# Uneven column split of the last down-projection tile and its final norm, with size-named scratch tags in the norm helper

A Trainium2 kernel in Tile, reviewed for correctness before it was run.

## The reference

~~~python
import jax, jax.numpy as jnp
from jax import lax
import numpy as np
D_MODEL = 1024
BATCH = 1
SEQ = 512
DEPTH = 1
CHUNK = 64
N_META = 16
META_PAD = CHUNK - N_META
Q_BLOCK = 128
FOX_HEADS = 8
FOX_HEAD_DIM = 64
FOX_WIDTH = FOX_HEADS * FOX_HEAD_DIM
GDN_HEADS = 8
GDN_HEAD_DIM = 64
GDN_WIDTH = GDN_HEADS * GDN_HEAD_DIM
GDN_CONV = 4
D_FF = 2816
FFN_CONV = 3
IN_SPLITS = (3 * FOX_WIDTH, FOX_HEADS, 3 * GDN_WIDTH, GDN_WIDTH, GDN_HEADS, GDN_HEADS, 2 * D_MODEL)
IN_WIDTH = 3 * FOX_WIDTH + FOX_HEADS + 4 * GDN_WIDTH + 2 * GDN_HEADS + 2 * D_MODEL
RMS_EPS = 1e-6
NEG_INF = -1e30
kernel_name = "hybrid_fox_gdn_convffn_meta"
def rms_norm(x, gain):
    xf = x.astype(jnp.float32)
    y = xf * lax.rsqrt(jnp.mean(xf * xf, axis=-1, keepdims=True) + RMS_EPS)
    return (y * gain.astype(jnp.float32)).astype(x.dtype)
def l2_norm(x):
    return x * lax.rsqrt(jnp.sum(x * x, axis=-1, keepdims=True) + RMS_EPS)
def causal_dwconv(x, w, b=None):
    k_width, ch = w.shape
    y = lax.conv_general_dilated(
        x, w[:, None, :].astype(x.dtype), window_strides=(1,), padding=[(k_width - 1, 0)],
        dimension_numbers=('NWC', 'WIO', 'NWC'), feature_group_count=ch)
    if b is not None:
        y = y + b.astype(x.dtype)
    return y
def split_cols(a, sizes):
    idx = []
    acc = 0
    for s in sizes[:-1]:
        acc += s
        idx.append(acc)
    return jnp.split(a, idx, axis=-1)
def forgetting_attention(q, k, v, log_f):
    bn, seq_len, heads, dh = q.shape
    lp = -(-seq_len // Q_BLOCK) * Q_BLOCK
    pad = lp - seq_len
    q, k, v = [jnp.pad(a, ((0, 0), (0, pad), (0, 0), (0, 0))) for a in (q, k, v)]
    c = jnp.cumsum(jnp.pad(log_f, ((0, 0), (0, pad), (0, 0))), axis=1).transpose(0, 2, 1)
    nblk = lp // Q_BLOCK
    qb = q.reshape(bn, nblk, Q_BLOCK, heads, dh).transpose(1, 0, 3, 2, 4)
    cb = c.reshape(bn, heads, nblk, Q_BLOCK).transpose(2, 0, 1, 3)
    kpos = jnp.arange(lp)
    scale = dh ** -0.5
    def block(args):
        q_i, c_i, i = args
        s = jnp.einsum('bhqd,bkhd->bhqk', q_i, k, preferred_element_type=jnp.float32) * scale
        s = s + c_i[..., None] - c[:, :, None, :]
        qpos = i * Q_BLOCK + jnp.arange(Q_BLOCK)
        s = jnp.where(kpos[None, :] <= qpos[:, None], s, NEG_INF)
        p = jax.nn.softmax(s, axis=-1).astype(v.dtype)
        return jnp.einsum('bhqk,bkhd->bqhd', p, v)
    o = lax.map(block, (qb, cb, jnp.arange(nblk)))
    return o.transpose(1, 0, 2, 3, 4).reshape(bn, lp, heads * dh)[:, :seq_len]
def gated_delta_rule(q, k, v, beta, g):
    bn, seq_len, heads, dk = q.shape
    dv = v.shape[-1]
    q = l2_norm(q.astype(jnp.float32)) * (dk ** -0.5)
    k = l2_norm(k.astype(jnp.float32))
    v = v.astype(jnp.float32)
    total = META_PAD + seq_len
    back = (-total) % CHUNK
    total = total + back
    n_chunks = total // CHUNK
    pad4 = ((0, 0), (META_PAD, back), (0, 0), (0, 0))
    pad3 = ((0, 0), (META_PAD, back), (0, 0))
    q, k, v = [jnp.pad(a, pad4).reshape(bn, n_chunks, CHUNK, heads, -1).transpose(0, 3, 1, 2, 4)
               for a in (q, k, v)]
    beta, g = [jnp.pad(a, pad3).reshape(bn, n_chunks, CHUNK, heads).transpose(0, 3, 1, 2)
               for a in (beta, g)]
    gc = jnp.cumsum(g, axis=-1)
    tril = jnp.tril(jnp.ones((CHUNK, CHUNK), dtype=bool))
    strict = jnp.tril(jnp.ones((CHUNK, CHUNK), dtype=bool), -1)
    decay = jnp.exp(jnp.where(tril, gc[..., :, None] - gc[..., None, :], NEG_INF))
    kb = k * beta[..., None]
    vb = v * beta[..., None]
    lmat = jnp.where(strict, jnp.einsum('bhncd,bhnsd->bhncs', kb, k) * decay, 0.0)
    eye = jnp.eye(CHUNK, dtype=jnp.float32)
    rhs = jnp.concatenate([vb, kb * jnp.exp(gc)[..., None]], axis=-1)
    sol = lax.linalg.triangular_solve(lmat + eye, rhs, left_side=True, lower=True, unit_diagonal=True)
    value, k_cumdecay = sol[..., :dv], sol[..., dv:]
    attn_intra = jnp.einsum('bhncd,bhnsd->bhncs', q, k) * decay
    q_dec = q * jnp.exp(gc)[..., None]
    k_tail = k * jnp.exp(gc[..., -1:] - gc)[..., None]
    chunk_decay = jnp.exp(gc[..., -1])
    def step(state, xs):
        value_n, kcd_n, attn_n, qd_n, kt_n, cd_n = xs
        v_new = value_n - jnp.einsum('bhcd,bhdv->bhcv', kcd_n, state)
        o_n = jnp.einsum('bhcd,bhdv->bhcv', qd_n, state) + jnp.einsum('bhcs,bhsv->bhcv', attn_n, v_new)
        state = state * cd_n[..., None, None] + jnp.einsum('bhcd,bhcv->bhdv', kt_n, v_new)
        return state, o_n
    xs = tuple(jnp.moveaxis(a, 2, 0) for a in (value, k_cumdecay, attn_intra, q_dec, k_tail, chunk_decay))
    state0 = jnp.zeros((bn, heads, dk, dv), jnp.float32)
    _, o = lax.scan(step, state0, xs)
    o = o.transpose(1, 0, 3, 2, 4).reshape(bn, total, heads, dv)
    return o[:, META_PAD:META_PAD + seq_len]
def hybrid_mixer(h, w_in, fgt_bias, gdn_conv_w, gdn_a_log, gdn_dt_bias, gdn_norm_w, gate_bias,
                 w_branch_fox, w_branch_gdn, w_out):
    bn, seq_len, _ = h.shape
    proj = h @ w_in.astype(h.dtype)
    fox_qkv, fox_f, gdn_qkv, gdn_z, gdn_b, gdn_a, gates = split_cols(proj, IN_SPLITS)
    fox_qkv = fox_qkv.reshape(bn, seq_len, 3, FOX_HEADS, FOX_HEAD_DIM)
    log_f = jax.nn.log_sigmoid(fox_f.astype(jnp.float32) + fgt_bias.astype(jnp.float32))
    o_fox = forgetting_attention(fox_qkv[:, :, 0], fox_qkv[:, :, 1], fox_qkv[:, :, 2], log_f)
    gdn_qkv = jax.nn.silu(causal_dwconv(gdn_qkv, gdn_conv_w))
    gdn_qkv = gdn_qkv.reshape(bn, seq_len, 3, GDN_HEADS, GDN_HEAD_DIM)
    beta = jax.nn.sigmoid(gdn_b.astype(jnp.float32))
    g = -jnp.exp(gdn_a_log.astype(jnp.float32)) * jax.nn.softplus(
        gdn_a.astype(jnp.float32) + gdn_dt_bias.astype(jnp.float32))
    o_gdn = gated_delta_rule(gdn_qkv[:, :, 0], gdn_qkv[:, :, 1], gdn_qkv[:, :, 2], beta, g)
    z = gdn_z.reshape(bn, seq_len, GDN_HEADS, GDN_HEAD_DIM).astype(jnp.float32)
    o_gdn = (rms_norm(o_gdn, gdn_norm_w) * jax.nn.silu(z)).astype(h.dtype).reshape(bn, seq_len, GDN_WIDTH)
    y_fox = o_fox @ w_branch_fox.astype(h.dtype)
    y_gdn = o_gdn @ w_branch_gdn.astype(h.dtype)
    gate = jax.nn.sigmoid(gates.astype(jnp.float32) + gate_bias.astype(jnp.float32)).astype(h.dtype)
    g_fox, g_gdn = gate[..., :D_MODEL], gate[..., D_MODEL:]
    return (g_fox * y_fox + g_gdn * y_gdn) @ w_out.astype(h.dtype)
def conv_ffn(h, w_up, conv_w, conv_b, w_down):
    u = causal_dwconv(h @ w_up.astype(h.dtype), conv_w, conv_b)
    gate, up = u[..., :D_FF], u[..., D_FF:]
    return (jax.nn.silu(gate) * up) @ w_down.astype(h.dtype)
def setup_inputs(seed: int = 0) -> dict:
    key = jax.random.key(seed)
    ks = jax.random.split(key, 20)
    f32 = jnp.float32
    def nrm(k, shape, scale):
        return jax.random.normal(k, shape, f32) * scale
    dt = jnp.exp(jax.random.uniform(ks[5], (DEPTH, GDN_HEADS), f32, np.log(1e-3), np.log(1e-1)))
    return {
        "x": nrm(ks[0], (BATCH, SEQ, D_MODEL), 1.0),
        "meta_tokens": nrm(ks[1], (N_META, D_MODEL), 1.0),
        "w_in": nrm(ks[2], (DEPTH, D_MODEL, IN_WIDTH), D_MODEL ** -0.5),
        "fgt_bias": 2.0 + nrm(ks[3], (DEPTH, FOX_HEADS), 0.5),
        "gdn_conv_w": nrm(ks[4], (DEPTH, GDN_CONV, 3 * GDN_WIDTH), GDN_CONV ** -0.5),
        "gdn_a_log": jnp.log(jax.random.uniform(ks[6], (DEPTH, GDN_HEADS), f32, 1.0, 16.0)),
        "gdn_dt_bias": dt + jnp.log(-jnp.expm1(-dt)),
        "gdn_norm_w": 1.0 + nrm(ks[7], (DEPTH, GDN_HEAD_DIM), 0.01),
        "gate_bias": nrm(ks[8], (DEPTH, 2 * D_MODEL), 0.01),
        "w_branch_fox": nrm(ks[9], (DEPTH, FOX_WIDTH, D_MODEL), FOX_WIDTH ** -0.5),
        "w_branch_gdn": nrm(ks[10], (DEPTH, GDN_WIDTH, D_MODEL), GDN_WIDTH ** -0.5),
        "w_out": nrm(ks[11], (DEPTH, D_MODEL, D_MODEL), D_MODEL ** -0.5),
        "norm_mix_w": 1.0 + nrm(ks[12], (DEPTH, D_MODEL), 0.01),
        "norm_ffn_w": 1.0 + nrm(ks[13], (DEPTH, D_MODEL), 0.01),
        "ffn_w_up": nrm(ks[14], (DEPTH, D_MODEL, 2 * D_FF), D_MODEL ** -0.5),
        "ffn_conv_w": nrm(ks[15], (DEPTH, FFN_CONV, 2 * D_FF), FFN_CONV ** -0.5),
        "ffn_conv_b": nrm(ks[16], (DEPTH, 2 * D_FF), 0.01),
        "ffn_w_down": nrm(ks[17], (DEPTH, D_FF, D_MODEL), D_FF ** -0.5),
        "norm_final_w": 1.0 + nrm(ks[18], (D_MODEL,), 0.01),
    }
def reference(x, meta_tokens, w_in, fgt_bias, gdn_conv_w, gdn_a_log, gdn_dt_bias, gdn_norm_w,
              gate_bias, w_branch_fox, w_branch_gdn, w_out, norm_mix_w, norm_ffn_w, ffn_w_up,
              ffn_conv_w, ffn_conv_b, ffn_w_down, norm_final_w):
    bn = x.shape[0]
    meta = jnp.broadcast_to(meta_tokens[None].astype(x.dtype), (bn, N_META, D_MODEL))
    h = jnp.concatenate([meta, x], axis=1)
    for layer in range(DEPTH):
        h = h + hybrid_mixer(rms_norm(h, norm_mix_w[layer]), w_in[layer], fgt_bias[layer],
                             gdn_conv_w[layer], gdn_a_log[layer], gdn_dt_bias[layer],
                             gdn_norm_w[layer], gate_bias[layer], w_branch_fox[layer],
                             w_branch_gdn[layer], w_out[layer])
        h = h + conv_ffn(rms_norm(h, norm_ffn_w[layer]), ffn_w_up[layer], ffn_conv_w[layer],
                         ffn_conv_b[layer], ffn_w_down[layer])
    return rms_norm(h, norm_final_w)[:, N_META:]
_first_inputs = setup_inputs
def setup_inputs(seed=0):
    import zlib
    import numpy as np
    out = dict(_first_inputs(seed))
    spreads = {}
    factors = {'gdn_norm_w': 8.0,
     'gate_bias': 8.0,
     'norm_mix_w': 7.61,
     'norm_ffn_w': 7.585,
     'ffn_conv_b': 7.949,
     'norm_final_w': 5.798}
    for name, (base, spread) in spreads.items():
        noise = np.random.default_rng([zlib.crc32(name.encode()), seed]).standard_normal(out[name].shape)
        drawn = base * np.exp(spread * noise) if base else spread * noise
        out[name] = __import__('jax').numpy.asarray(drawn.astype(out[name].dtype))
    for name, factor in factors.items():
        out[name] = (out[name] * factor).astype(out[name].dtype)
    return out
_narrow_inputs = setup_inputs
def setup_inputs(seed=0):
    out = dict(_narrow_inputs(seed))
    wider = {'gdn_norm_w': 4.96,
     'gate_bias': 4.43,
     'norm_ffn_w': 5.23,
     'ffn_conv_b': 5.05,
     'norm_final_w': 6.51}
    for name, times in wider.items():
        mean = out[name].mean()
        out[name] = (mean + times * (out[name] - mean)).astype(out[name].dtype)
    return out
_drawn_inputs = setup_inputs
def setup_inputs(seed=0):
    import zlib
    import numpy as np
    out = dict(_drawn_inputs(seed))
    spreads = {}
    factors = {}
    for name, (base, spread) in spreads.items():
        noise = np.random.default_rng([zlib.crc32(name.encode()), seed]).standard_normal(out[name].shape)
        drawn = base * np.exp(spread * noise) if base else spread * noise
        out[name] = __import__('jax').numpy.asarray(drawn.astype(out[name].dtype))
    for name, factor in factors.items():
        out[name] = (out[name] * factor).astype(out[name].dtype)
    return out
~~~

## The kernel before

This version passed the check below.

Parts that the change does not touch are left out, as marked.

~~~python
import math
from contextlib import ExitStack, nullcontext
import numpy as np
import concourse.bass as bass
import concourse.tile as tile
from concourse import mybir
from concourse._compat import with_exitstack
from concourse.bass_isa import ReduceOp
from concourse.masks import make_identity
F32 = mybir.dt.float32
F32R = mybir.dt.float32r
I32 = mybir.dt.int32
AF = mybir.ActivationFunctionType
ALU = mybir.AluOpType
AX = mybir.AxisListType
PSUM = bass.MemoryType.PSUM
DRAM = bass.MemoryType.DRAM
P = 128
D = 1024
KT = D // P
T = 528
NM = 16
OFF = 14
TO = T - OFF
SEQ = 512
DFF = 2816
FT = DFF // P
NCH = 9
C = 64
TP = NCH * C
EPS = 1e-6
GATES = list(range(8, 16)) + list(range(8))
TMPB = {'y': 2, 'cv': 2, 'th': 1, 'sq': 1}
SZB = 2
SOLVEP = 300
BF_A = 3
BFM = (0, 1, 3)
BPARTS = 1
INORDER = ()
W0K = 2
CC_AT = 1
N_WARM = 8
LAG = 0
X_AHEAD = 1
XPRIO = 1000
CSTQ = 1
MXC = 1
FQP = 200000
FXT = ("qf2", "kf2")
LATE = (1, 3, 2, 2)
BEHIND = 0
URGENT = 100000
FOXP = 100000
SOON_W = 200
SOON_E = 200
SOON_B = 100
F2B = 4
GRP = 4
N_EARLY = 11
N_FOX = 3
X_AT = 6
TAIL1 = [(2, 0, 6), (1, 0, 2)]
TAIL2 = [(1, 2, 6), (0, 0, 8)]
TAIL_N = 1
PLAN = "p0 m v0 p1 v1 v2 p2 p3 p4 p5 v3 p6 p7 p8 f t0 F F s0 f f f q0 f u0 k0 u1 w0 f s1 f f s2 s3 s4 s5 f a0 f f F F s6 a1 f s7 s8 f f"
NEG = -1e30
LN_EXP = "natural_log_exp_and_others"
PG_MIX, PG_FFN, PG_FIN, PG_GB, PG_SB, PG_AL, PG_NW = 0, 8, 16, 24, 40, 41, 49
PG_GC, PG_FC, PG_FB = 50, 98, 230
PG_N = 274
C_HM, C_PM, C_SG, C_SEL, C_M0, C_M1, C_HM2, C_R1, C_R2, C_AB = 0, 2, 6, 7, 39, 151, 279, 281, 409, 473
C_N = 601
AR = 104
T_X = 6 * 128
T_M = T_X + 5 * 2 * AR
@with_exitstack
def hybrid_block(ctx: ExitStack, tc: tile.TileContext, xT, w_in, w_bg, w_bf, w_out, w_up, w_down,
# ... lines 78 to 83 left out
    keep = ctx.enter_context(tc.tile_pool(name="keep", bufs=1))
    wraw = ctx.enter_context(tc.tile_pool(name="wraw", bufs=3))
    whi = ctx.enter_context(tc.tile_pool(name="whi", bufs=2))
    wlo = ctx.enter_context(tc.tile_pool(name="wlo", bufs=2))
    dram = ctx.enter_context(tc.tile_pool(name="dram", bufs=1, space=DRAM))
    mmp = ctx.enter_context(tc.tile_pool(name="mmp", bufs=3, space=PSUM))
    cst = keep.tile([P, C_N], F32, name="cst")
    prm = keep.tile([P, PG_N], F32, name="prm")
    ident = keep.tile([P, P], F32, name="ident")
    ones = keep.tile([P, P], F32, name="ones")
    epsb = keep.tile([P, 2], F32, name="epsb")
    dve.memset(ones, 1.0)
    dve.memset(epsb[:, 0:1], EPS)
    dve.memset(epsb[:, 1:2], 64.0 * EPS)
    make_identity(nc, ident)
    warm = mmp.tile([P, 512], F32, tag="mm", name="ps_warm")
    for i in range(N_WARM):
        pe.matmul(warm[:, 0:P], ident, ident, start=True, stop=True)
    def weights(src, k, name, eng=None, parts=1, cut=True):
        n = k * P
        raw = wraw.tile([P, 8 * P], F32, tag="raw", name=f"raw_{name}")
        hi = whi.tile([P, 8 * P], F32R, tag="hi", name=f"hi_{name}")
        lo = wlo.tile([P, 8 * P], F32R, tag="lo", name=f"lo_{name}")
        step = n // parts
        load = step if cut else n
        for a in range(0, n, load):
# ... lines 110 to 114 left out
        return hi, lo
    def product(ps, wh, wl, xh, xl, k0, k, a, b, first=True, last=True, w0=0):
        for i in range(k):
            ws = slice((w0 + i) * P, (w0 + i + 1) * P)
            pe.matmul(ps, wh[:, ws], xh[:, k0 + i, a:b], start=first and i == 0, stop=False)
            pe.matmul(ps, wh[:, ws], xl[:, k0 + i, a:b], start=False, stop=False)
            pe.matmul(ps, wl[:, ws], xh[:, k0 + i, a:b], start=False, stop=last and i == k - 1)
    def behind(eng):
        return tc.issue_after(next(i for i in reversed(nc.cur_bb.bb.instructions) if i.engine == eng.engine))
    def ln_exp_table():
        with behind(act):
            act.preload_act_table_set(LN_EXP)
    def norm_scale(pl, y, parts, n):
        v = pl.tile([P, n], F32, tag="nv", bufs=1, name="nv")
        t = pl.tile([P, n], F32, tag="nt", bufs=1, name="nt")
        for ps, a, b in parts:
            act.activation(y[:, a:b], ps, AF.Ln, scale=1.0 / D, bias=epsb[:, 0:1])
            dve.tensor_scalar(v[:, a:b], ps, 1.0 / D, EPS, op0=ALU.mult, op1=ALU.add)
        act.activation(y, y, AF.Exp, scale=-0.5)
        dve.tensor_tensor(t, y, y, op=ALU.mult)
        dve.scalar_tensor_tensor(t, t, -0.5, v, op0=ALU.mult, op1=ALU.mult)
        dve.scalar_tensor_tensor(y, t, 1.5, y, op0=ALU.add, op1=ALU.mult)
    ld = dram.tile([NCH, 4, P, C], F32, name="ld")
    xd = dram.tile([P, 32, 32], F32, name="xd")
    td = dram.tile([C, 32, 32], F32, name="td")
    x0d = dram.tile([8, 16, 16], F32, name="x0d")
    zd = dram.tile([4, P, TO], F32, name="zd")
    gd = dram.tile([16, P, TO], F32, name="gd")
    sd, rd = (dram.tile([4, 2, SEQ], F32, name=n) for n in ("sd", "rd"))
    qd = dram.tile([12, P, T], F32, name="qd")
    mix_ctx = ExitStack()
    mixp = mix_ctx.enter_context(tc.tile_pool(name="mixp", bufs=1, side="right"))
    gps_ctx = ExitStack()
    gps = gps_ctx.enter_context(tc.tile_pool(name="gps", bufs=1, space=PSUM))
    def bank(tag, name):
        return gps.tile([P, 512], F32, tag=tag, name=name, bufs=2 if tag == "a" else 3)
    ogT = mixp.tile([P, 4, TO], F32, name="ogT")
    proj_ctx = ExitStack()
    projp = proj_ctx.enter_context(tc.tile_pool(name="projp", bufs=1, side="right"))
    xh = projp.tile([P, KT, T], F32R, name="xh")
    xl = projp.tile([P, KT, T], F32R, name="xl")
    rstd = projp.tile([P, T], F32, name="rstd")
    rstdh = projp.tile([P, T], F32, name="rstdh")
    HALF = ((0, 264), (264, T))
    HALFO = ((OFF, OFF + 258), (OFF + 258, T))
# ... lines 160 to 176 left out
    def begin(i, halves, banks="mm"):
# ... lines 178 to 182 left out
        for h, (a, b) in enumerate(halves):
            tag = banks if isinstance(banks, str) else banks[h]
            ps = mmp.tile([P, 512], F32, tag="mm", name=f"ps_in{i}") if tag == "mm" else bank(tag, f"ps_in{i}")
# ... lines 186 to 197 left out
    with tc.tile_pool(name="inp", bufs=1) as inp:
        xr = inp.tile([P, KT, T], F32, name="xr")
        nc.scalar.dma_start(prm, par)
        w01, raw01 = [], []
        for i in range(2):
            raw01.append(wraw.tile([P, 8 * P], F32, tag="raw", name=f"raw_in{i}"))
            w01.append((inp.tile([P, 8 * P], F32R, name="hi_in0"), inp.tile([P, 8 * P], F32R, name="lo_in0")) if i == 0 else
                       (whi.tile([P, 8 * P], F32R, tag="hi", name="hi_in1"), wlo.tile([P, 8 * P], F32R, tag="lo", name="lo_in1")))
# ... lines 206 to 213 left out
        acc0 = inp.tile([P, T], F32, name="acc0")
        act.preload_act_table_set(LN_EXP)
        for k in range(KT):
# ... lines 217 to 228 left out
            sq = inp.tile([P, T], F32, tag="sq", bufs=3, name="sq") if k else acc0
            act.activation(sq, xr[:, k, :], AF.Square)
            if k:
                dve.tensor_tensor(acc0, acc0, sq, op=ALU.add)
        for i, banks in enumerate((("mm", "mm"), ("mm", "b"))):
            begun[i] = [((mmp.tile([P, 512], F32, tag="mm", name=f"ps_in{i}") if t == "mm" else bank(t, f"ps_in{i}"))[:, :b - a], a, b)
# ... lines 235 to 241 left out
        with behind(nc.sync) if CSTQ == 1 else behind(act) if CSTQ == 2 else nullcontext():
            (nc.sync if CSTQ == 1 else nc.scalar).dma_start(cst, consts)
        parts = []
        for a, b in HALF:
            ps = bank("a", "ps_n")[:, :b - a]
            pe.matmul(ps, ones, acc0[:, a:b], start=True, stop=True)
            parts.append((ps, a, b))
        begin(2, HALF, "b")
        with tc.high_priority():
            norm_scale(inp, rstd, parts, T)
        dve.tensor_scalar(rstdh, rstd, 0.5, None, op0=ALU.mult)
    note("rstd", rstd)
    fil = proj_ctx.enter_context(tc.tile_pool(name="fil", bufs=3, side="right"))
    gbh = projp.tile([P, 16], F32, name="gbh")
    dve.tensor_scalar(gbh, prm[:, PG_GB:PG_GB + 16], 0.5, None, op0=ALU.mult)
    def z_tile(p):
        zh = fil.tile([P, T], F32, tag="fil", name=f"z{p}")[:, 0:TO]
        th = fil.tile([P, T], F32, tag="fil", name=f"zt{p}")[:, 0:TO]
# ... lines 260 to 265 left out
    def gate_tile(i):
        gt = fil.tile([P, T], F32, tag="fil", name=f"g{i}")[:, 0:TO]
# ... lines 268 to 272 left out
    def fox_tile(j):
        t = fil.tile([P, T], F32, tag="fil", name=f"x{j}")
# ... lines 275 to 285 left out
    KTL = [(0, 512, 0, 112, 0, 0), (112, 400, 112, 128, 512, 512), (240, 272, 240, 128, 912, 912),
           (368, 144, 256, 128, 1184, 1296), (496, 16, 496, 16, 1328, 1440)]
    NS, NP = 1344, 1456
# ... lines 289 to 292 left out
    def fox_tiles(pl, pairs):
        ks = pl.tile([P, 2, T], F32R, name=f"ks{pairs[0]}")
        qh = pl.tile([P, 2, SEQ], F32R, name=f"qh{pairs[0]}")
        ql = pl.tile([P, 2, SEQ], F32R, name=f"ql{pairs[0]}")
        for h2 in range(2):
            pool.memset(ql[(1 - h2) * C:(2 - h2) * C, h2, :].bitcast(F32), 0.0)
        vh = pl.tile([P, 5, 3, C], F32R, name=f"vh{pairs[0]}")
        vl = pl.tile([P, 5, 3, C], F32R, name=f"vl{pairs[0]}")
        pool.tensor_copy(vh[:, :, 1, :], ones[:, 0:1].unsqueeze(2).broadcast_to([P, 5, C]))
        pool.memset(vl[:, :, 1, :].bitcast(F32), 0.0)
        for t in (vh, vl):
            pool.memset(t[:, 4, 0:3:2, :].bitcast(F32), 0.0)
        for p in pairs:
            fox.ks[p], fox.qh[p], fox.ql[p], fox.vh[p], fox.vl[p] = ks, qh, ql, vh, vl
            fox.vt[p] = pl.tile([NM, P], F32, name=f"vt{p}")
    def fox_q(p):
        qf = fox.tmp(f"qf{p}")
        QH, QL = fox.qh[p], fox.ql[p]
# ... lines 311 to 322 left out
    def fox_k(p):
        kf = fox.tmp(f"kf{p}")
        KS = fox.ks[p]
# ... lines 326 to 336 left out
    def fox_v(p):
        vf = fox.tmp(f"vf{p}")
        VH, VL = fox.vh[p], fox.vl[p]
# ... lines 340 to 347 left out
        for j in range(4):
            pe.transpose(pv[:, j * P:(j + 1) * P], vf[:, j * P:(j + 1) * P], ident)
        pe.transpose(pw[0:NM, 0:P], vf[:, SEQ:T], ident)
        act.activation(fox.vt[p], pv[0:NM, 0:P], AF.Copy)
        for ps, js, n in ((pv, slice(0, 4), P), (pw, slice(4, 5), NM)):
# ... lines 353 to 356 left out
    def fox_scores(p, h2):
        h, ks_, qh, ql = 2 * p + h2, fox.ks[p], fox.qh[p], fox.ql[p]
        s = fox.fx.tile([P, NS], F32, tag="s", bufs=2, name="s")
        mx = fox.pool.tile([P, SEQ], F32, tag="mx", bufs=fox.bufs, name="mx")
        for j, (c0, n, m0, dw, so, po) in enumerate(KTL):
            np_ = P if j < 4 else NM
            ps = fox.bank("ps_s")
            ks = slice(j * P, j * P + np_)
            pe.matmul(ps[0:np_, m0:], ks_[:, h2, ks], qh[:, h2, m0:], start=True, stop=False)
            pe.matmul(ps[0:np_, m0:], ks_[:, h2, ks], ql[:, h2, m0:], start=False, stop=True)
            nb = negc[0:np_, j, h:h + 1]
            mask = cst[0:np_, C_M0:C_M0 + dw] if j == 0 else cst[0:np_, C_M1:C_M1 + dw]
# ... lines 369 to 372 left out
            if j == 1:
                if MXC:
                    act.activation(mx[:, 0:c0], s[:, 0:c0], AF.Copy)
                else:
                    dve.tensor_copy(mx[:, 0:c0], s[:, 0:c0])
                dve.tensor_tensor(mx[:, c0:], s[:, c0:SEQ], s[:, so:so + n], op=ALU.max)
            elif j:
                dve.tensor_tensor(mx[0:np_, c0:], mx[0:np_, c0:], s[0:np_, so:so + n], op=ALU.max)
        mb = fox.pool.tile([P, SEQ], F32, tag="mb", bufs=fox.bufs, name="mb")
# ... lines 382 to 388 left out
    def fox_values(p, h2, s, den):
        VH, VL, PH, PL = fox.vh[p], fox.vl[p], PHb[h2], PLb[h2]
# ... lines 391 to 395 left out
        o = fps.tile([P, 512], F32, tag="o", bufs=2, name="ps_fo")
# ... lines 397 to 405 left out
    with ExitStack() as gctx:
        gp = gctx.enter_context(tc.tile_pool(name="gp", bufs=1))
        subp = proj_ctx.enter_context(tc.tile_pool(name="sp", bufs=1, side="right"))
        ep_ctx = ExitStack()
        ep = ep_ctx.enter_context(tc.tile_pool(name="ep", bufs=1, side="right"))
        def tmp(tag, name):
            return ep.tile([P, T], F32, tag=tag, name=name, bufs=TMPB[tag])
        def main(ap):
            return ap.rearrange("p (n c) -> p n c", c=C)
        hmE = ep.tile([104, P], F32R, name="hmE")
# ... lines 416 to 418 left out
        selR = ep.tile([P, 32], F32R, name="selR")
        pool.tensor_copy(selR, cst[:, C_SEL:C_SEL + 32])
        eA = gp.tile([P, 8], F32, name="eA")
        act.activation(eA, prm[:, PG_AL:PG_AL + 8], AF.Exp)
        sbs = gp.tile([72, 1], F32, name="sbs")
        dve.tensor_tensor(sbs, prm[0:72, PG_SB:PG_SB + 1], cst[0:72, C_SG:C_SG + 1], op=ALU.mult)
        VB = gp.tile([P, NCH, 4, C], F32, name="VB")
        R1, R2, KB, AB = [], [], [], ep.tile([104, 2, TP], F32R, name="AB")
        def chunk_constants():
            for i in range(2):
                r1 = ep.tile([104, 4, 2, C], F32R, name=f"r1_{i}")
# ... lines 430 to 432 left out
                r2 = ep.tile([104, 2, C], F32R, name=f"r2_{i}")
# ... lines 434 to 436 left out
                kb = ep.tile([P, 4, P], F32, name=f"kb_{i}")
# ... lines 438 to 454 left out
        W = 5 * 24
# ... lines 456 to 476 left out
        LA = gp.tile([P, NCH, 4, 2, C], F32, name="LA")
# ... lines 478 to 481 left out
        X = tab[:, T_X:T_M].rearrange("p (j w r) -> p j w r", w=2, r=AR)
# ... lines 483 to 491 left out
        negc = mixp.tile([P, 5, 8], F32, name="negc")
        ps = bank("a", "ps_c")
        for k, (lhs, rhs, a, b) in enumerate(((later0, sp0[:, 1:5], 0, 4), (upto, sp0[:, 0:1], 0, 1),
                                              (later1, sp0[:, 1:5], 1, 5), (ones, before, 1, 5))):
            pe.matmul(ps[:, a * 8:b * 8], lhs, rhs, start=k == 0, stop=k == 3, skip_group_check=True)
        act.activation(negc.rearrange("p a b -> p (a b)"), ps[:, 0:40], AF.Copy, scale=2.0)
        ps = bank("a", "ps_g")
        for k, lhs in enumerate((within, in0, in1)):
            pe.matmul(ps[:, k * 40:(k + 1) * 40], lhs, g, start=True, stop=True)
        act.activation(gc.rearrange("p a b -> p (a b)"), ps[:, 0:40], AF.Copy)
        tot = ps[:, 40:120].rearrange("p (i j h) -> p i j h", i=2, h=8)
        cd = gp.tile([P, 4, NCH], F32, name="cd")
# ... lines 504 to 512 left out
        tokf = gp.tile([P, 5, 2, 8], F32, name="tokf")
        act.activation(tokf[:, :, 0, :], sp1, AF.Exp, scale=-1.0)
        def token_log(kind, ss, sc):
# ... lines 516 to 522 left out
            return ps[:, 0:40].rearrange("p (j h) -> p j h", h=8)
        def to_rows(w, parts, n):
            for t, c in parts:
                hi = X[:, :, w, c:c + 8]
                dve.tensor_copy(hi.bitcast(F32R), t)
# ... lines 528 to 534 left out
        kq = gp.tile([P, 4, 2, NCH, C], F32, name="kq")
        pool.memset(kq[:, :, :, 0, NM:], 0.0)
        pool.memset(VB[:, 0], 0.0)
        CUT = NM + 256
        def gdn_tile(kind, pair, ss=None):
# ... lines 540 to 557 left out
            dve.scalar_tensor_tensor(d1, main(th[:, NM:]), 1.0, main(a[:, NM:]), op0=ALU.add, op1=ALU.mult)
            sq = tmp("sq", f"sq{idx}")
            sqh, sql = (subp.tile([P, 1024], F32R, tag=t, name=n)[:, 0:T] for t, n in (("LS", f"sqh{idx}"), ("X", f"sql{idx}")))
            for t in (sqh, sq):
                act.activation(t[:, 0:NM], d0, AF.Square)
                act.activation(main(t[:, NM:T]), d1, AF.Square)
            dve.tensor_tensor(sql, sq, sqh.bitcast(F32), op=ALU.subtract)
            sel = selR[:, pair * 8:pair * 8 + 8]
            for i, t in enumerate((sqh, sql)):
# ... lines 567 to 605 left out
        def chunk_pre(n):
# ... lines 607 to 616 left out
            pd = bank("a", "ps_d")
            pe.matmul(pd, r2.rearrange("p a b -> p (a b)"), r1f, start=True, stop=True)
            dx = ep.tile([P, 512], F32, tag="dx", bufs=2, name="dx")
            act.activation(dx, pd, AF.Exp)
            pa = bank("b", "ps_e")
            pe.matmul(pa, hmE, r1f, start=True, stop=True)
            ex = ep.tile([P, 512], F32, tag="ex", bufs=2, name="ex")
            act.activation(ex, pa, AF.Exp)
            pk = bank("b", "ps_kk")
            for p in range(4):
                pe.matmul(pk[:, p * P:(p + 1) * P], kb[:, p, :], kq[:, p, :, n, :],
                          start=True, stop=True)
            dve.tensor_tensor(LA[:, n].rearrange("p a b c -> p (a b c)"), pk, dx, op=ALU.mult)
            if n % 2 == 0 and n < NCH - 1:
# ... lines 631 to 633 left out
                for i in range(2):
                    kt = gp.tile([P, 4, C], F32, tag="kt", bufs=NCH - 1, name="kt")
# ... lines 636 to 654 left out
        def solve_meta():
            L0, X0 = (subp.tile([P, 1024], F32, tag=t, name=n)[0:8, 0:256].rearrange("p (a b) -> p a b", b=16)
# ... lines 657 to 659 left out
            solve(L0, X0, 16, lambda: subp.tile([P, 256], F32, tag="sub", name="sub0"))
# ... lines 661 to 664 left out
        TZ = gp.tile([P, 32, 32], F32, name="TZ")
        def solve_blocks(_):
            LS, X = (subp.tile([P, 1024], F32, tag=n, name=n).rearrange("p (a b) -> p a b", b=32) for n in ("LS", "X"))
# ... lines 668 to 670 left out
            with tc.high_priority(offset=SOLVEP):
                solve(LS, X, 32, lambda: subp.tile([P, 256], F32, tag="sub", name="sub"))
# ... lines 673 to 681 left out
        def join_blocks(g):
            ms = range(g * 16, g * 16 + 16)
            pz = bank("a", "ps_z3")
            for m in ms:
                for r in range(0, P, C):
                    pe.matmul(pz[r + 32:r + C, m % 16 * 32:m % 16 * 32 + 32], LA2[r:r + 32, 4 + m, 0, 32:],
                              TZ[r:r + 32, m, :], start=True, stop=True)
            for r in range(0, P, C):
                act.activation(TZ[r + 32:r + C, ms.start:ms.stop], pz[r + 32:r + C].rearrange("p (a b) -> p a b", b=32),
                               AF.Copy, scale=-1.0)
            pz = bank("a", "ps_z4")
            for m in ms:
                for r in range(0, P, C):
                    pe.matmul(pz[r:r + 32, m % 16 * 32:m % 16 * 32 + 32], TZ[r + 32:r + C, m, :],
                              LA2[r + 32:r + C, 4 + m, 0, 32:], start=True, stop=True)
            for r in range(0, P, C):
                act.activation(LA2[r:r + 32, 4 + ms.start:4 + ms.stop, 0, 32:],
                               pz[r:r + 32].rearrange("p (a b) -> p a b", b=32), AF.Copy)
        S = gp.tile([P, 4, C], F32, name="S")
        ssn_, rsn_, rsv_ = (gp.tile([P, 3, 3, 4], F32, name=n) for n in ("ssn", "rsn", "rsv"))
        rst_ = gp.tile([P, 3, 3, 4], F32, name="rst")
        ON = []
        def heads(ps, o, lhsT, rhs, pairs, start=True, stop=True):
            for p in pairs:
                for h2 in range(2):
                    rows = slice(h2 * C, (h2 + 1) * C)
                    pe.matmul(ps[rows, o + p * C:o + (p + 1) * C], lhsT(rows, p), rhs[rows, p, :],
                              start=start is True or start == p, stop=stop, skip_group_check=start is not True)
        def chunk_step(n):
            p1, p2 = bank("b", "ps_1"), bank("b", "ps_2")
            kt = KTn[n] if n < NCH - 1 else None
            vn = gp.tile([P, 4, C], F32, tag="vn", bufs=2, name="vn")
            scd = r = None
            if n:
                r = gp.tile([P, 4, C], F32, tag="r", bufs=2, name="r")
                if n < NCH - 1:
                    scd = gp.tile([P, 4, C], F32, tag="scd", bufs=2, name="scd")
                    dve.tensor_tensor(scd, S, cd[:, :, n:n + 1].broadcast_to([P, 4, C]), op=ALU.mult)
            with tc.high_priority(offset=URGENT):
                for g in range(0, 4, GRP):
# ... lines 722 to 726 left out
                    if n:
                        heads(p2, 0, lambda rows, p: kq[rows, p, 1, n, :], S, pairs, start=0, stop=False)
                    act.activation(vn[:, ps].rearrange("p a b -> p (a b)"), p1[:, 256 + g * C:256 + (g + GRP) * C], AF.Copy)
                    if n < NCH - 1:
# ... lines 731 to 737 left out
            o = gp.tile([P, 256], F32, tag="o", bufs=4, name="o")
            act.activation(o, p2[:, 0:256], AF.Copy)
            sq = gp.tile([P, 256], F32, tag="osq", name="osq")
            act.activation(sq, o, AF.Square)
            dve.tensor_reduce(ssn_[:, n // 3, n % 3, :], sq.rearrange("p (a b) -> p a b", b=C), axis=AX.X, op=ALU.add)
            ON.append(o)
        def chunk_norm(i):
# ... lines 745 to 752 left out
        def chunk_out(n):
# ... lines 754 to 760 left out
            sz = gp.tile([P, 4, C], F32, tag="sz", bufs=SZB, name="sz")[:, :, 0:w]
# ... lines 762 to 785 left out
        for step in PLAN.split():
            n = int(step[1:] or (step[0] in "fF"))
            if fx is None and step[0] in "qs":
                ep_ctx.close()
                fx_ctx = ExitStack()
                fx = fx_ctx.enter_context(tc.tile_pool(name="fx", bufs=1, side="right", reuse_waits="tile"))
                fox_tiles(fx, [0])
                fox.qt = fx.tile([P, 4, 2], F32, name="qt")
                fox.ktn = fx.tile([P, 4, NM], F32, name="ktn")
                fox.fx, fox.pool, fox.bufs = fx, fx, 1
                fox.tmp = lambda name: fx.tile([P, T], F32, tag="tmp", bufs=2, name=name)
# ... lines 797 to 803 left out
    ofp = ctx.enter_context(tc.tile_pool(name="ofp", bufs=1, reuse_waits="tile"))
    ofT = ofp.tile([P, 4, TO], F32, name="ofT")
    with ExitStack() as fctx:
        fp = fctx.enter_context(tc.tile_pool(name="fp", bufs=1, reuse_waits="tile"))
        f2 = fctx.enter_context(tc.tile_pool(name="f2", bufs=F2B, reuse_waits="tile"))
        fps_ctx = ExitStack()
        fps = fps_ctx.enter_context(tc.tile_pool(name="fps", bufs=1, space=PSUM, reuse_waits="tile"))
        fox_tiles(fp, [1, 3])
        for p in (2,):
            fox.ks[p], fox.qh[p], fox.ql[p], fox.vh[p], fox.vl[p] = (t[0] for t in (fox.ks, fox.qh, fox.ql, fox.vh, fox.vl))
            fox.vt[p] = fp.tile([NM, P], F32, name=f"vt{p}")
        for i in range(2):
            ph = fp.tile([P, NP], F32R, name=f"ph{i}")
            pl = fp.tile([P, NP], F32R, name=f"pl{i}")
            for t in (ph, pl):
                pool.memset(t[:, 1184:1296].bitcast(F32), 0.0)
                pool.memset(t[:, 1440:].bitcast(F32), 0.0)
            PHb.append(ph)
            PLb.append(pl)
        fox.pool, fox.bufs = fp, 2
        fox.tmp = lambda name: (fox.fx.tile([P, T], F32, tag="tmp", bufs=2, name=name) if name in FXT
                                else f2.tile([P, T], F32, tag="tmp", name=name))
        fox.bank = lambda name: fps.tile([P, 512], F32, tag="s", bufs=3, name=name)
        fox.bank("ps_first")
        nm = fp.tile([48, 4, 2], F32, name="nm")
        st = fp.tile([48, 4, 2], F32, name="st")
# ... lines 830 to 834 left out
        def first_queries():
            tq = fps.tile([P, 512], F32, tag="o", bufs=2, name="ps_t")
            for p in range(4):
                for h2 in range(2):
                    r, k = slice(h2 * C, (h2 + 1) * C), slice(h2 * 32, h2 * 32 + NM)
                    pe.matmul(tq[k, p * 2:p * 2 + 2], fox.ktn[r, p, :], fox.qt[r, p, :], start=True, stop=True)
            for h2 in range(2):
                k = slice(h2 * 32, h2 * 32 + NM)
# ... lines 843 to 845 left out
            pt = fp.tile([8, 2, NM], F32, name="pt")
            red = fp.tile([8, 2, 2], F32, name="red")
# ... lines 848 to 855 left out
            pk = fp.tile([NM, 2, 4, 2], F32, name="pk")
            dve.tensor_copy(pk.rearrange("p h a q -> p (h a q)"), tq[0:NM, 128:144])
            for h2 in range(2):
                r = slice(h2 * C, (h2 + 1) * C)
                for p in range(4):
                    pe.matmul(tq[r, 192 + p * 2:194 + p * 2], fox.vt[p][:, r], pk[:, h2, p], start=True, stop=True)
            dve.tensor_copy(ofT[:, :, 0:2], tq[:, 192:200].rearrange("p (a b) -> p a b", b=2))
        def fox_pair(p):
# ... lines 864 to 870 left out
            den = fp.tile([P, SEQ], F32, tag="den", bufs=2, name="den")
# ... lines 872 to 875 left out
            if p < 3:
                nc.sync.dma_start(sd[p], den[0:P:C])
                rc = fp.tile([P, 8], F32, tag="rc", name="rc")
# ... lines 879 to 881 left out
                for h2 in range(2):
                    nc.sync.dma_start(den[h2 * C:(h2 + 1) * C], rd[p, h2:h2 + 1].broadcast_to([C, SEQ]))
                dve.tensor_tensor(o, o, den, op=ALU.mult)
                return
            with tc.high_priority(offset=FOXP):
# ... lines 887 to 889 left out
                rc = fp.tile([P, 4, 2], F32, tag="rc", name="rc")
                dve.reciprocal(rc, pd.rearrange("p (a b) -> p a b", b=P)[:, :, 0:P:C])
                for j in range(4):
                    for h2 in range(2):
                        pe.matmul(pb[h2 * C:(h2 + 1) * C, j * P:(j + 1) * P], rc[:, j, h2:h2 + 1].broadcast_to([P, C]), ident,
                                  start=True, stop=True)
            divide = lambda a, b: dve.tensor_tensor(o[:, a:b], o[:, a:b], pb[:, a:b], op=ALU.mult)
            with tc.high_priority(offset=FOXP):
# ... lines 898 to 909 left out
    HO = ((0, 258), (258, TO))
    rb_ctx = ExitStack()
    b2 = rb_ctx.enter_context(tc.tile_pool(name="b2", bufs=3, side="right", reuse_waits="tile"))
    rb = rb_ctx.enter_context(tc.tile_pool(name="rb", bufs=1, side="right", reuse_waits="tile"))
    mg = rb.tile([P, KT, TO], F32, name="mg")
    ogl, ogh = (rb.tile([P, 4, TO], F32R, name=n) for n in ("ogl", "ogh"))
    def btmp(name):
        return b2.tile([P, TO], F32, tag="tmp", name=name)
    pairs_of_tiles = {}
    def branch_weights(src, name, e):
        if e % 2 == 0:
            pairs_of_tiles[name] = weights(src[e // 2].rearrange("p k c -> p (k c)"), 8, f"{name}{e}", None, BPARTS, False)
        return *pairs_of_tiles[name], e % 2 * 4
    for p in range(4):
        split(ogh[:, p], ogl[:, p], ogT[:, p])
    for e in range(KT):
# ... lines 926 to 928 left out
        for a, b in HO:
            ps = mmp.tile([P, 512], F32, tag="mm", name="ps_bg")
# ... lines 931 to 933 left out
    late = ctx.enter_context(tc.tile_pool(name="late", bufs=1, reuse_waits="tile"))
    uh = late.tile([P, KT, TO], F32R, name="uh")
    ul = late.tile([P, KT, TO], F32R, name="ul")
    h2 = late.tile([P, KT, TO], F32, name="h2")
    rstd2 = late.tile([P, TO], F32, name="rstd2")
    for k in range(KT):
        nc.sync.dma_start(h2[:, k, :], xT[:, k, OFF:])
    with ExitStack() as bctx:
        bp = bctx.enter_context(tc.tile_pool(name="bp", bufs=1, reuse_waits="tile"))
        rf = rb_ctx.enter_context(tc.tile_pool(name="rf", bufs=1, side="right", reuse_waits="tile"))
        ofl, ofh = (rf.tile([P, 4, TO], F32R, name=n) for n in ("ofl", "ofh"))
        mh, ml = (bp.tile([P, KT, TO], F32R, name=n) for n in ("mh", "ml"))
        for p in range(4):
            if p < 3:
                split(ofh[:, p], ofl[:, p], ofT[:, p])
            else:
                with tc.high_priority(offset=FOXP):
                    split(ofh[:, p, 0:258], ofl[:, p, 0:258], ofT[:, p, 0:258])
                    with behind(dve):
                        last_divide(256, SEQ)
                    split(ofh[:, p, 258:], ofl[:, p, 258:], ofT[:, p, 258:])
        begun_bf = {}
        for e in range(BF_A):
            w = branch_weights(w_bf, "bf", e)
            pss = [mmp.tile([P, 512], F32, tag="mm", name="ps_bf") if 2 * e + i in BFM else fox.bank("ps_bf") for i in range(2)]
            for ps, (a, b) in zip(pss, HO):
                product(ps[:, :b - a], *w[:2], ofh, ofl, 0, 3, a, b, last=False, w0=w[2])
            begun_bf[e] = *w, pss
        fps_ctx.close()
        for e in range(KT):
# ... lines 964 to 966 left out
            for i, (a, b) in enumerate(HO):
                if pss:
                    ps = pss[i]
                    product(ps[:, :b - a], wh, wl, ofh, ofl, 3, 1, a, b, first=False, w0=w0 + 3)
                else:
                    ps = mmp.tile([P, 512], F32, tag="mm", name="ps_bf")
# ... lines 973 to 978 left out
        lps = ctx.enter_context(tc.tile_pool(name="lps", bufs=5, space=PSUM, reuse_waits="tile"))
        def lbank(name):
            return lps.tile([P, 512], F32, tag="l", name=name)
        acc = bp.tile([P, TO], F32, name="acc2")
        ln_exp_table()
        for e in range(KT):
# ... lines 985 to 992 left out
            if e == 0:
                act.activation(acc, h2[:, e], AF.Square)
            else:
                sq = btmp("sq2")
                act.activation(sq, h2[:, e], AF.Square)
                pool.tensor_tensor(acc, acc, sq, op=ALU.add)
        parts = []
        for a, b in HO:
            ps = mmp.tile([P, 512], F32, tag="mm", name="ps_n2")[:, :b - a]
            pe.matmul(ps, ones, acc[:, a:b], start=True, stop=True)
            parts.append((ps, a, b))
        with tc.high_priority():
            norm_scale(bp, rstd2, parts, TO)
        note("h2", h2.rearrange("p a b -> p (a b)"))
    rb_ctx.close()
    mix_ctx.close()
    with ExitStack() as uctx:
        ap = uctx.enter_context(tc.tile_pool(name="ap", bufs=1, reuse_waits="tile"))
        u2 = uctx.enter_context(tc.tile_pool(name="u2", bufs=9, reuse_waits="tile"))
        fh = ap.tile([P, FT, SEQ], F32R, name="fh")
        fl = ap.tile([P, FT, SEQ], F32R, name="fl")
        def utmp(name):
            return u2.tile([P, TO], F32, tag="tmp", name=name)
        def up_tile(i):
# ... lines 1017 to 1022 left out
            w = prm[:, PG_FC + 3 * i:PG_FC + 3 * i + 3]
            o = utmp(f"v{i}")[:, 0:SEQ]
            act.activation(o, y[:, 2:], AF.Identity, scale=w[:, 2:3], bias=prm[:, PG_FB + i:PG_FB + i + 1])
            dve.scalar_tensor_tensor(o, y[:, 1:TO - 1], w[:, 1:2], o, op0=ALU.mult, op1=ALU.add)
            dve.scalar_tensor_tensor(o, y[:, 0:SEQ], w[:, 0:1], o, op0=ALU.mult, op1=ALU.add)
            return o
        for f in range(FT):
# ... lines 1030 to 1036 left out
        acc = ap.tile([P, SEQ], F32, name="acc3")
        rstd3 = ap.tile([P, SEQ], F32, name="rstd3")
        def down_weights(e, c):
            k0, kn = ((0, 8), (8, 8), (16, 6))[c]
            return k0, kn, weights(w_down[e, :, k0:k0 + kn].rearrange("p k c -> p (k c)"), kn, f"dn{e}_{c}")
        def residual(e, ps, a, b):
            h3 = h2[:, e, 2 + a:2 + b]
            dve.tensor_tensor(h3, h3, ps, op=ALU.add)
            if e == 0:
                act.activation(acc[:, a:b], h3, AF.Square)
            else:
                sq = utmp("sq3")[:, 0:b - a]
                act.activation(sq, h3, AF.Square)
                if e < KT - 1 or a == 0:
                    pool.tensor_tensor(acc[:, a:b], acc[:, a:b], sq, op=ALU.add)
            act.activation(h3, h3, AF.Copy, scale=prm[:, PG_FIN + e:PG_FIN + e + 1])
            return sq if e else None
        ln_exp_table()
        for e in range(KT - 1):
            ps = mmp.tile([P, 512], F32, tag="mm", name="ps_dn")
            for c in range(3):
                k0, kn, (wh, wl) = down_weights(e, c)
                product(ps, wh, wl, fh, fl, k0, kn, 0, SEQ, first=c == 0, last=c == 2)
            residual(e, ps, 0, SEQ)
        dw = {}
        def last_half(a, b, parts):
            for c, i, n in parts:
                if c not in dw or (a and c == 0):
                    dw[c] = down_weights(KT - 1, c)
                k0, kn, (wh, wl) = dw[c]
                first, last = (c, i) == (2 if a else 0, 0), (c, i + n) == ((0, 8) if a else (2, 6))
                product(ps[a], wh, wl, fh, fl, k0 + i, n, a, b, first=first, last=last, w0=i)
        def scaled(i, a, b):
            h3 = h2[:, 2 * i:2 * i + 2, 2 + a:2 + b]
            dve.tensor_tensor(h3, h3, rstd3[:, a:b].unsqueeze(1).broadcast_to([P, 2, b - a]), op=ALU.mult)
            (nc.sync if i % 2 else nc.scalar).dma_start(out[:, 2 * i:2 * i + 2, a:b], h3)
        ps = {a: mmp.tile([P, 512], F32, tag="mm", name="ps_dn")[:, 0:256] for a in (0, 256)}
        pn = {}
        last_half(0, 256, [(0, 0, 8), (1, 0, 8), (2, 0, 6)])
        pn[0] = mmp.tile([P, 512], F32, tag="mm", name="ps_n3")[:, 0:256]
        last_half(256, SEQ, TAIL1)
        with tc.high_priority():
            residual(KT - 1, ps[0], 0, 256)
            with behind(pe):
                pe.matmul(pn[0], ones, acc[:, 0:256], start=True, stop=True)
            norm_scale(u2, rstd3[:, 0:256], [(pn[0], 0, 256)], 256)
        for i in range(TAIL_N):
            scaled(i, 0, 256)
        pn[256] = mmp.tile([P, 512], F32, tag="mm", name="ps_n3")[:, 0:256]
        pe.matmul(pn[256], ones, acc[:, 256:SEQ], start=True, stop=False)
        last_half(256, SEQ, TAIL2)
        with tc.high_priority():
            sq = residual(KT - 1, ps[256], 256, SEQ)
            pe.matmul(pn[256], ones, sq, start=False, stop=True)
        for i in range(TAIL_N, 4):
            with behind(dve):
                scaled(i, 0, 256)
        with tc.high_priority():
            norm_scale(u2, rstd3[:, 256:], [(pn[256], 0, 256)], 256)
        for i in range(4):
            scaled(i, 256, SEQ)
def _tiles(w):
    k, n = w.shape
    return np.ascontiguousarray(w.reshape(k // P, P, n // P, P).transpose(2, 1, 0, 3))
def _twos(t):
    n, p, k, m = t.shape
    return np.ascontiguousarray(t.reshape(n // 2, 2, p, k, m).transpose(0, 2, 1, 3, 4).reshape(n // 2, p, 2 * k, m))
def _cols(v):
    return v.reshape(-1, P).T
def _constants():
# ... lines 1107 to 1126 left out
    m1 = np.where(r[:, None] <= np.arange(128)[None, :], 0.0, NEG)
    parts = [hm, pm, sg, sel.reshape(P, 32), m0, m1, hm2, r1.reshape(P, 2 * C), r2, ab.reshape(P, 2 * C)]
    t, u = r[:, None], r[None, :]
    sums = [(t <= u) & (t // C == u // C), t <= u - NM, t <= u + P - NM, t <= u, t + 0 * u < C, t + 0 * u >= C]
    abt = np.tile(ab[:AR].transpose(2, 1, 0), (2, 1, 1))
    tabs = [*sums, np.tile(abt[:, None], (1, 5, 1, 1)).reshape(P, -1), t < NM]
    return [np.ascontiguousarray(np.concatenate([q.astype(np.float32) for q in p], 1)) for p in (parts, tabs)]
def layout(inputs):
    a = {k: np.asarray(v) for k, v in inputs.items()}
# ... lines 1136 to 1169 left out
_INS = ["xT", "w_in", "w_bg", "w_bf", "w_out", "w_up", "w_down", "par", "consts", "tabs"]
def kernel(**inputs):
    import concourse.bacc as bacc
    from concourse.bass_utils import run_bass_kernel_spmd
    nc = bacc.Bacc("TRN2", target_bir_lowering=False, num_devices=1)
    arrays = layout(inputs)
    args = [nc.dram_tensor(n, arrays[n].shape, F32, kind="ExternalInput").ap() for n in _INS]
    out = nc.dram_tensor("out", (P, KT, SEQ), F32, kind="ExternalOutput").ap()
    with tile.TileContext(nc, schedule_with_timeline_sim=True) as tc:
        hybrid_block(tc, *args, out)
    r = run_bass_kernel_spmd(nc, [arrays], core_ids=[0])
    got = r.results[0]["out"]
    return np.ascontiguousarray(got.transpose(2, 1, 0).reshape(1, SEQ, D))
~~~

## The change

The last of the eight down-projection output tiles is computed in two column parts, so that the first part's final RMS norm, and the scaling and store of its first tile pair, can overlap the second part's matmuls. This version moves the split from 256/256 to 288/224 through a constant `CUT3`, which leaves less work after the last matmul. `norm_scale` now names its scratch tags by width, so the two parts of different width get separate `nv` and `nt` buffers and the second norm need not wait for the first to release them.

~~~diff
--- before.py
+++ after.py
@@ -61,8 +61,9 @@
 X_AT = 6
 TAIL1 = [(2, 0, 6), (1, 0, 2)]
 TAIL2 = [(1, 2, 6), (0, 0, 8)]
 TAIL_N = 1
+CUT3 = 288
 PLAN = "p0 m v0 p1 v1 v2 p2 p3 p4 p5 v3 p6 p7 p8 f t0 F F s0 f f f q0 f u0 k0 u1 w0 f s1 f f s2 s3 s4 s5 f a0 f f F F s6 a1 f s7 s8 f f"
 NEG = -1e30
 LN_EXP = "natural_log_exp_and_others"
 PG_MIX, PG_FFN, PG_FIN, PG_GB, PG_SB, PG_AL, PG_NW = 0, 8, 16, 24, 40, 41, 49
@@ -124,10 +125,10 @@
     def ln_exp_table():
         with behind(act):
             act.preload_act_table_set(LN_EXP)
     def norm_scale(pl, y, parts, n):
-        v = pl.tile([P, n], F32, tag="nv", bufs=1, name="nv")
-        t = pl.tile([P, n], F32, tag="nt", bufs=1, name="nt")
+        v = pl.tile([P, n], F32, tag=f"nv{n}", bufs=1, name="nv")
+        t = pl.tile([P, n], F32, tag=f"nt{n}", bufs=1, name="nt")
         for ps, a, b in parts:
             act.activation(y[:, a:b], ps, AF.Ln, scale=1.0 / D, bias=epsb[:, 0:1])
             dve.tensor_scalar(v[:, a:b], ps, 1.0 / D, EPS, op0=ALU.mult, op1=ALU.add)
         act.activation(y, y, AF.Exp, scale=-0.5)
@@ -1058,9 +1059,9 @@
                 k0, kn, (wh, wl) = down_weights(e, c)
                 product(ps, wh, wl, fh, fl, k0, kn, 0, SEQ, first=c == 0, last=c == 2)
             residual(e, ps, 0, SEQ)
         dw = {}
-        def last_half(a, b, parts):
+        def last_part(a, b, parts):
             for c, i, n in parts:
                 if c not in dw or (a and c == 0):
                     dw[c] = down_weights(KT - 1, c)
                 k0, kn, (wh, wl) = dw[c]
@@ -1069,33 +1070,33 @@
         def scaled(i, a, b):
             h3 = h2[:, 2 * i:2 * i + 2, 2 + a:2 + b]
             dve.tensor_tensor(h3, h3, rstd3[:, a:b].unsqueeze(1).broadcast_to([P, 2, b - a]), op=ALU.mult)
             (nc.sync if i % 2 else nc.scalar).dma_start(out[:, 2 * i:2 * i + 2, a:b], h3)
-        ps = {a: mmp.tile([P, 512], F32, tag="mm", name="ps_dn")[:, 0:256] for a in (0, 256)}
+        ps = {a: mmp.tile([P, 512], F32, tag="mm", name="ps_dn")[:, 0:n] for a, n in ((0, CUT3), (CUT3, SEQ - CUT3))}
         pn = {}
-        last_half(0, 256, [(0, 0, 8), (1, 0, 8), (2, 0, 6)])
-        pn[0] = mmp.tile([P, 512], F32, tag="mm", name="ps_n3")[:, 0:256]
-        last_half(256, SEQ, TAIL1)
+        last_part(0, CUT3, [(0, 0, 8), (1, 0, 8), (2, 0, 6)])
+        pn[0] = mmp.tile([P, 512], F32, tag="mm", name="ps_n3")[:, 0:CUT3]
+        last_part(CUT3, SEQ, TAIL1)
         with tc.high_priority():
-            residual(KT - 1, ps[0], 0, 256)
+            residual(KT - 1, ps[0], 0, CUT3)
             with behind(pe):
-                pe.matmul(pn[0], ones, acc[:, 0:256], start=True, stop=True)
-            norm_scale(u2, rstd3[:, 0:256], [(pn[0], 0, 256)], 256)
+                pe.matmul(pn[0], ones, acc[:, 0:CUT3], start=True, stop=True)
+            norm_scale(u2, rstd3[:, 0:CUT3], [(pn[0], 0, CUT3)], CUT3)
         for i in range(TAIL_N):
-            scaled(i, 0, 256)
-        pn[256] = mmp.tile([P, 512], F32, tag="mm", name="ps_n3")[:, 0:256]
-        pe.matmul(pn[256], ones, acc[:, 256:SEQ], start=True, stop=False)
-        last_half(256, SEQ, TAIL2)
+            scaled(i, 0, CUT3)
+        pn[CUT3] = mmp.tile([P, 512], F32, tag="mm", name="ps_n3")[:, 0:SEQ - CUT3]
+        pe.matmul(pn[CUT3], ones, acc[:, CUT3:SEQ], start=True, stop=False)
+        last_part(CUT3, SEQ, TAIL2)
         with tc.high_priority():
-            sq = residual(KT - 1, ps[256], 256, SEQ)
-            pe.matmul(pn[256], ones, sq, start=False, stop=True)
+            sq = residual(KT - 1, ps[CUT3], CUT3, SEQ)
+            pe.matmul(pn[CUT3], ones, sq, start=False, stop=True)
         for i in range(TAIL_N, 4):
             with behind(dve):
-                scaled(i, 0, 256)
+                scaled(i, 0, CUT3)
         with tc.high_priority():
-            norm_scale(u2, rstd3[:, 256:], [(pn[256], 0, 256)], 256)
+            norm_scale(u2, rstd3[:, CUT3:], [(pn[CUT3], 0, SEQ - CUT3)], SEQ - CUT3)
         for i in range(4):
-            scaled(i, 256, SEQ)
+            scaled(i, CUT3, SEQ)
 def _tiles(w):
     k, n = w.shape
     return np.ascontiguousarray(w.reshape(k // P, P, n // P, P).transpose(2, 1, 0, 3))
 def _twos(t):
~~~

## The check

The check is the build for the chip, then a run in the instruction-level simulator with its race detector on. The run must end, and the outputs must be finite and agree with the reference within bounds. The ways it can end:

A. it passes
B. a data race: two accesses to the same memory (SBUF, PSUM or DRAM) that nothing orders, a PSUM bank conflict among them
C. a semaphore race: a wait that different increments can meet, or an increment or clear that is not ordered with a wait and can change what the wait sees
D. deadlock or hang: instructions wait on each other for ever, whether the build finds the cycle, the simulator stops, or the run times out
E. NaN or inf turns up in an output or on the way
F. wrong values: finite, but they differ from the reference by more than the check allows
G. a read of memory that was never written or still holds another tile's data, or an access out of bounds
H. the build refuses the kernel: no space, an operand or instruction that the hardware rules do not allow, or a check of the builder such as low-precision accumulation
I. the chip stops the program with an error

## The review, before the run

**SBUF space (least trusted).** `tag=f"nv{n}"` gives `u2` four scratch tags where it had two. Before, these took 2 × 1024 B. Now they take 2 × 1152 + 2 × 896 = 4096 B per partition, so 2048 B more.

The pools live in the FFN phase, in bytes per partition:
- `keep`: 2404 + 1096 + 512 + 512 + 8 = 4532.
- `wraw`, `whi`, `wlo`: 12288 + 8192 + 8192 = 28672.
- `ofT`: 8224.
- `late`: 3 × 16448 + 2056 = 51400.
- `ap`: 2 × 45056 + 2 × 2048 = 94208.
- `u2` temporaries: 9 × 2056 = 18504.
- norm scratch: 4096.

The sum is 209636, or about 209960 with each tile padded to 32 B. The Trainium skill's SBUF page gives about 208 KiB usable, 212992 B, so roughly 3 KB stay free. `rb_ctx.close()` and `mix_ctx.close()` come before `u2` opens. The remaining risk is a small tile in the omitted lines. The other callers pass `T` and `TO` once each into their own pools, so their footprint does not change.

**Scratch reuse.** Each width is used once in `u2`, so no slot is recycled between the two norms. This removes a wait and adds none. The extra addresses belonged to closed right-side pools such as `mixp`, whose `ogT` is last read in the branch phase. Tile orders that reuse.

**PSUM.** `mmp` has three one-bank slots. The first-write order is unchanged: `ps[0]`, `ps[CUT3]`, `pn[0]`, `pn[CUT3]`. The fourth tile takes a slot released by the previous `ps_dn` or by `ps[0]` after `residual(KT - 1, ps[0], 0, CUT3)`, neither of which depends on it. Widths 288 and 224 fit the 512-column bank. Every accumulation group has its own bank, so no `start` clears another group's bits.

**Accumulation flags.** `last_part` tests `a` only for truth, and 288 is as true as 256. For the second part, start is at (2, 0) and stop at (0, 8). `TAIL1` and `TAIL2` cover 6 + 2 + 6 + 8 = 22 k-tiles once each.

**Weight slots.** Chunks 1 and 2 are still in the two `whi`/`wlo` buffers when the second part uses them, and chunk 0 is loaded again. This is as before.

**Slices.**
- `product` reads `xh[:, k, a:b]` with widths 288 and 224, matching `ps[a]`.
- `residual` writes `h2` columns 2:290 and 290:514.
- `acc[:, 0:CUT3]` and `acc[:, CUT3:SEQ]` partition the row.
- The part with `a != 0` returns `sq`, which the second `pn[CUT3]` matmul adds. It is neither dropped nor counted twice.
- `norm_scale` gets `rstd3[:, CUT3:]`, 224 wide, with the part `(pn[CUT3], 0, SEQ - CUT3)`.
- No 256 or `last_half` remains in this tail. `last_divide(256, SEQ)` belongs to the attention code.

**F32R at width 224.** Narrow F32R moving operands already occur: `fox_scores` runs `qh[:, h2, m0:]` with `m0 = 496`, 16 columns. Width 224 may affect speed, but it is legal and even, and it starts at an even offset.

**Ordering and races.** The `behind(pe)` and `behind(dve)` edges sit at the same places and point back to earlier instructions, so they form no cycle. Output stores cover columns 0:288 and 288:512 of each tile pair and are disjoint. All semaphores are generated by Tile, and no manual wait changes.

**Uninitialised reads.** `rstd3`, `v` and `t` are fully written at their exact width before use. The `rstd3` broadcast in `scaled` uses the same `a:b` as the norm.

**Numerics.** Per-column arithmetic is unchanged: the same three hi/lo products, the same Newton step, and the same k order within each part. Columns 256–287 only move from the second part's k order to the first's, an fp32 rounding difference.

Chances: A 0.91, B 0.01, C 0.005, D 0.015, E 0.005, F 0.015, G 0.01, H 0.025, I 0.005.
Forecast: A.

## The result

The version passed the check. It also gave the right result on a Trainium2 chip.

## Which parts matter

Each of these was run through the same check:

- the change without its part at lines 128 to 129 (from `v = pl.tile([P, n], F32, tag="nv", bufs=1, name="nv")`) of the kernel before: passed the check

## Why

The change moves a column boundary, so every consumer of that boundary has to move with it. They all do.

**Column coverage.** `residual(KT - 1, ps[0], 0, CUT3)` and `residual(KT - 1, ps[CUT3], CUT3, SEQ)` update `h2` columns 2:290 and 290:514. The `scaled` calls multiply and store 0:288 and 288:512, with the loops over `range(TAIL_N)` and `range(TAIL_N, 4)` covering all four pairs on the first side and `range(4)` on the second. Had one loop kept `scaled(i, 0, 256)`, output columns 256 to 287 of those pairs would never have been stored (not run).

**The sum of squares.** The first part takes the branch `if e < KT - 1 or a == 0:` and adds its square into `acc`. The second part skips it and returns `sq`. `pn[CUT3]` opens on `acc[:, CUT3:SEQ]` with `start=True, stop=False` and closes on `sq`. Each column therefore counts the last tile's square once. The pool's late write to `acc[:, 0:CUT3]` is disjoint from the early read of `acc[:, CUT3:SEQ]`.

**Truth of the boundary.** `last_part` uses `a` as a flag in `(2 if a else 0, 0)` and `(a and c == 0)`. With 288 the second part still starts at chunk 2 and reloads chunk 0. Its k-tiles are 6 + 2 + 6 + 8 = 22, each once.

**PSUM slots.** In the tail the `mm` tiles are first written in the order `ps[0]`, `ps[CUT3]`, `pn[0]`, `pn[CUT3]`. With three slots the fourth can take the slot of `ps[0]`, whose last reader is the first `residual`, earlier in the code and independent of `pn[CUT3]`. Each group has a bank to itself, and 288 and 224 columns fit the 512 of a bank. By the Trainium skill's PSUM page, a starting matmul clears the written bits of its whole bank on the quadrants it writes, here all 128 partitions, so separate banks matter here.

**Weight slots.** The order of loads is chunks 0, 1, 2, then 0 again, over two `hi` slots. The second part finishes with chunk 2 at `(2, 0, 6)` in `TAIL1` and with chunk 1 at `(1, 2, 6)` in `TAIL2`, both before `(0, 0, 8)`, so the reload waits on no use that comes after it in the code. Swapping the two entries of `TAIL2` would set the stop flag, which `last_part` ties to `(0, 8)`, before the last matmuls of the group (not run).

**Scratch tags.** `f"nv{n}"` and `f"nt{n}"` give the two norms separate slots, at 2304 + 1792 = 4096 bytes per partition in `u2`. The run with the old tags also passed. There the tags are shared, each slot is sized to the larger width, and the second norm's scratch writes wait for the first norm, which lies earlier in the code and does not need the second. The rename is therefore not what makes the result right. It costs 1792 bytes more than the shared tags at the new widths.

**SBUF.** The review's count of about 209960 bytes lies under the usable space of about 208 KiB that the skill's SBUF page gives, and the build accepted the kernel.

The evidence does not settle whether the new split or the separate tags make the kernel faster, since no times are shown. It also does not show the exact space left in SBUF, or which other values of `CUT3` would pass.

## On a chip

The version gave the right result on a Trainium2 chip, so for that run the chip agrees with the simulator's pass. Whether the shorter second part saves time on the chip is open, because nothing shown gives a duration.

## The review in hindsight

The forecast was right. The deciding step was following 288 through every slice, the start and stop pairs, and the truth test on `a`, together with the check that the returned `sq` "is neither dropped nor counted twice". The SBUF sum was the sensible place for least trust: it put the four scratch tags in the FFN phase, where the change adds space, and estimated about 3 KB free; the build's acceptance shows that they fit, not how much is left.

There is one small flaw. The review says that columns 256–287 "only move from the second part's k order to the first's". They also move from a sum of squares finished in PSUM, by the second matmul on `sq`, to one finished by `pool.tensor_tensor` into `acc`. The test `a == 0` in `residual` shows it. The effect is again only rounding, so the conclusion stands.

The review also could have said that the rename is optional: shared tags at width 288 would have been safe in code order, as the run without that part confirms.

## What to carry to other kernels

When a split point moves, list every use of the old boundary: slices, dictionary keys, truth tests, start and stop flags, stores and norm widths. Check that the parts still cover each column once.
When a tag is renamed by size, add up the new slots in the phase where SBUF is fullest. Then ask whether the shared tag was already safe; here it was, so the rename bought separate buffers and not correctness.
